# A change to a kernel

A Trainium2 kernel in Tile. Each change is traced through the code before it is run; then its result is given, and at the end why.

## The inputs

From the reference program:

~~~python
D_MODEL = 1024
BATCH = 1
SEQ = 2048
DEPTH = 1
GLA_HEADS = 4
GLA_DK = 64
GLA_DV = 128
GLA_GATE_RANK = 16
GLA_GATE_TAU = 16.0
GLA_CHUNK = 64
GLA_QK = GLA_HEADS * GLA_DK
GLA_V = GLA_HEADS * GLA_DV
ATTN_HEADS = 8
ATTN_HEAD_DIM = 64
ATTN_DIM = ATTN_HEADS * ATTN_HEAD_DIM
DILATED_PAIRS = ((128, 1), (512, 4), (2048, 16))
ATTN_BLOCK = 128
MIX_WIDTH = GLA_V + ATTN_DIM
IN_SPLITS = (GLA_QK, GLA_QK, GLA_V, GLA_V, GLA_GATE_RANK, ATTN_DIM, ATTN_DIM, ATTN_DIM)
IN_WIDTH = sum(IN_SPLITS)
D_FF = 2816
CONV_WIDTH = 3
N_MOD = 6
EPS = 1e-6
kernel_name = "hybrid_gla_dilated_attn_convffn_block"
_drawn_inputs = setup_inputs
def setup_inputs(seed: int = 0) -> dict:
    key = jax.random.key(seed)
    ks = jax.random.split(key, 17)
    f32 = jnp.float32
    L = DEPTH
    def nrm(k, shape, scale):
        return jax.random.normal(k, shape, f32) * scale
    return {
        "x": nrm(ks[0], (BATCH, SEQ, D_MODEL), 1.0),
        "c": nrm(ks[1], (BATCH, D_MODEL), 1.0),
        "w_ada": nrm(ks[2], (L, D_MODEL, N_MOD * D_MODEL), 0.5 * D_MODEL ** -0.5),
        "b_ada": nrm(ks[3], (L, N_MOD * D_MODEL), 0.02),
        "norm1_g": 1.0 + nrm(ks[4], (L, D_MODEL), 0.02),
        "w_in": nrm(ks[5], (L, D_MODEL, IN_WIDTH), D_MODEL ** -0.5),
        "gla_w_gate": nrm(ks[6], (L, GLA_GATE_RANK, GLA_QK), GLA_GATE_RANK ** -0.5),
        "gla_b_gate": nrm(ks[7], (L, GLA_QK), 0.02),
        "gla_norm_g": 1.0 + nrm(ks[8], (L, GLA_DV), 0.02),
        "q_norm_g": 1.0 + nrm(ks[9], (L, ATTN_HEAD_DIM), 0.02),
        "k_norm_g": 1.0 + nrm(ks[10], (L, ATTN_HEAD_DIM), 0.02),
        "w_out": nrm(ks[11], (L, MIX_WIDTH, D_MODEL), MIX_WIDTH ** -0.5),
        "norm2_g": 1.0 + nrm(ks[12], (L, D_MODEL), 0.02),
        "w_up": nrm(ks[13], (L, D_MODEL, 2 * D_FF), D_MODEL ** -0.5),
        "conv_w": nrm(ks[14], (L, CONV_WIDTH, 2 * D_FF), CONV_WIDTH ** -0.5),
        "conv_b": nrm(ks[15], (L, 2 * D_FF), 0.02),
        "w_down": nrm(ks[16], (L, D_FF, D_MODEL), D_FF ** -0.5),
    }
def setup_inputs(seed=0):
    import zlib
    import numpy as np
    out = dict(_drawn_inputs(seed))
    spreads = {}
    factors = {'norm1_g': 8.0,
     'gla_b_gate': 8.0,
     'gla_norm_g': 8.0,
     'q_norm_g': 8.0,
     'k_norm_g': 8.0,
     'norm2_g': 8.0,
     'conv_b': 8.0}
    for name, (base, spread) in spreads.items():
        noise = np.random.default_rng([zlib.crc32(name.encode()), seed]).standard_normal(out[name].shape)
        drawn = base * np.exp(spread * noise) if base else spread * noise
        out[name] = __import__('jax').numpy.asarray(drawn.astype(out[name].dtype))
    for name, factor in factors.items():
        out[name] = (out[name] * factor).astype(out[name].dtype)
    return out
~~~

## The kernel

This version passes the check below. Parts that the changes do not touch are left out, as marked.

~~~python
import math
from contextlib import ExitStack
import numpy as np
import concourse.bass as bass
import concourse.tile as tile
from concourse import mybir
from concourse.masks import make_identity
F32 = mybir.dt.float32
F32R = mybir.dt.float32r
U32 = mybir.dt.uint32
AF = mybir.ActivationFunctionType
ALU = mybir.AluOpType
# ... lines 13 to 15 left out
P = 128
T = 512
NCH = 4
KD = 8
NF = 22
EPS = 1e-6
BIG = 1e30
# ... lines 23 to 26 left out
ORDER = "W0 V0 q0 q1 q2 g0 q3 V1 q4 g1 q5 q6 g2 q7 g3 W1".split()
CONST_COLS = {}
TC = dict(schedule_with_timeline_sim=True)
# ... lines 30 to 43 stand in the diff
    j1, q1 = r1 // 4, r1 % 4
    j4, b4, l4 = p // 32, (p % 32) // 8, p % 8
    m = ((j1[:, None] == j4[None, :]) & (l1[:, None] == l4[None, :])).astype(np.float64)
    cols["x1"] = m
    cols["x4"] = m.T
# ... lines 49 to 56 stand in the diff
    off = 0
    arrs = []
    for n, a in cols.items():
        CONST_COLS[n] = (off, a.shape[1])
        off += a.shape[1]
        arrs.append(np.asarray(a, np.float32))
    return np.ascontiguousarray(np.concatenate(arrs, 1))
def mask_table():
    p = np.arange(P) % 32
    q = np.arange(32)
    ms = []
    for s in (16, 8, 4, 2, 1):
        same = p[:, None] // (2 * s) == q[None, :] // (2 * s)
        ms.append(same & (p[:, None] % (2 * s) < s) & (q[None, :] % (2 * s) >= s))
    return np.ascontiguousarray(np.concatenate(ms, 1).astype(np.uint32))
# ... lines 72 to 78 stand in the diff
    acc = 0.0
    done = object()
    for _ in b:
# ... lines 82 to 86 left out
    for _ in a:
# ... lines 88 to 91 left out
    for _ in b:
# ... lines 93 to 98 left out
    for _ in a:
# ... lines 100 to 103 left out
class K:
    def __init__(self, tc, A, ctx):
        self.tc, self.nc, self.A, self.ctx = tc, tc.nc, A, ctx
# ... lines 107 to 110 left out
        self.wlo = pool("wlo", 4)
        self.hp = pool("hp", 10)
# ... lines 113 to 116 left out
        self.at = pool("at", 1)
# ... lines 118 to 127 left out
    def C(self, name):
        o, n = CONST_COLS[name]
        return self.ct[:, o:o + n]
    def pa(self, name="psa"):
        return self.psa.tile([P, T], F32, name="psa")
# ... lines 133 to 137 left out
    def copy(self, out, in_):
        self.evac += 1
        if self.evac % 2:
            self.nc.scalar.copy(out, in_)
        else:
            self.nc.vector.tensor_copy(out, in_)
    def consts(self):
        nc, A = self.nc, self.A
# ... lines 146 to 148 left out
        self.mk = self.cload("masks", MASKS.shape, U32)
        self.halo = self.const.tile([P, 44, 2], F32, name="halo")
        raw = self.at.tile([P, T], F32, name="graw", tag="pt", bufs=5)
        self.gw = self.const.tile([96, 256], F32R, name="gw")
        self.tie(nc.vector.memset(raw[0:96, 0:256], 0.0), self.lastmm)
        for r in (0, 32, 64):
            self.loads.append(nc.sync.dma_start(raw[r:r + 16, 0:256], A["gla_w_gate"]))
            if r < 64:
                self.loads.append(nc.sync.dma_start(raw[r + 16:r + 17, 0:256], A["gla_b_gate"]))
        nc.vector.tensor_copy(self.gw, raw[0:96, 0:256])
        nc.vector.tensor_tensor(self.gw[32:64], raw[32:64, 0:256], self.gw[32:64].bitcast(F32), op=ALU.subtract)
        self.gB = self.cload("gla_norm_g", (P, P))
# ... lines 161 to 169 stand in the diff
        for i in range(2):
            t = self.const.tile([P, 4, P], F32, name=f"sbd{i}")
            nc.vector.memset(t, 0.0)
            self.sb.append(t)
    def scratch(self):
        d = lambda n, s: self.dr.tile(list(s), F32, name=n)
        self.D = []
        for c in range(NCH):
            self.D.append(dict(
                gq=d(f"gq{c}", [2, P, T]), gk=d(f"gk{c}", [2, P, T]), gv=d(f"gv{c}", [T, T]), rg=d(f"rg{c}", [T, T]),
                la=d(f"la{c}", [T, 256]),
                q=d(f"q{c}", [4, P, T]), qn=d(f"qn{c}", [4, P, T]), k=d(f"k{c}", [4, P, T]), kn=d(f"kn{c}", [4, P, T]), k4=d(f"k4{c}", [4, P, T]), v=d(f"v{c}", [4, T, P]),
                y=d(f"y{c}", [8, P, T]), x1=d(f"x1{c}", [8, P, T])))
    def wslot(self, src, n=1024):
        nc = self.nc
        raw = self.wraw.tile([P, 1088], F32, name="wraw")
# ... lines 186 to 188 left out
        hi = self.whi.tile([P, 1088], F32R, name="whi")
        lo = self.wlo.tile([P, 1088], F32R, name="wlo")
# ... lines 191 to 193 left out
    def wblock(self, src, k, m):
        hi, lo = self.wslot(src, k * m)
# ... lines 196 to 232 left out
    def weights(self, name, *idx, ahead=3):
# ... lines 234 to 236 left out
        key, w = self.wready[self.wpos]
# ... lines 238 to 241 left out
    def mm3(self, ps, ws, hs, first=True, shared=False):
# ... lines 243 to 249 left out
        self.hist.append((n, self.lastmm))
    def ada_setup(self):
        nc, c = self.nc, self.A["c"]
        self.cond = self.const.tile([P, 1024], F32, name="cond")
        nc.sync.dma_start(self.cond, bass.AP(tensor=c.tensor, offset=c.offset, ap=[[0, P], [1, 1024]]))
        tab = self.cload("tables", [P, sum(TABS)])
        o = np.cumsum((0,) + TABS)
        self.n1, self.n2, self.ba, self.qg, self.kg, cw, self.cb, qsc = (tab[:, o[i]:o[i + 1]] for i in range(len(TABS)))
        self.cw = cw.rearrange("p (a b) -> p a b", a=3)
        self.qgs = self.const.tile([P, 4], F32, name="qgs")
        self.kgs = self.const.tile([P, 1], F32, name="kgs")
        self.ones = self.const.tile([P, P], F32R, name="ones")
# ... lines 262 to 268 stand in the diff
        nc.vector.scalar_tensor_tensor(self.cond, th, 1.0, self.cond, op0=ALU.add, op1=ALU.mult)
        nc.vector.tensor_scalar(self.qgs, qsc, self.qg[:, 0:1], -0.5, op0=ALU.mult, op1=ALU.mult)
        nc.vector.tensor_scalar(self.kgs, self.kg, -0.5, None, op0=ALU.mult)
        self.mod = self.const.tile([P, 48], F32, name="mod")
        self.G1 = self.const.tile([P, KD], F32, name="G1")
        self.G2 = self.const.tile([P, KD], F32, name="G2")
    def tie(self, inst, to):
        self.tc.add_manual_dep(inst.ins, to.ins.name, mybir.DependencyInfo(mybir.DependencyClass.Sync, mybir.DependencyReason.DATA))
    def after(self, inst):
        self.tc.add_manual_dep(inst.ins, self.gate_ins.ins.name, mybir.DependencyInfo(mybir.DependencyClass.Sync, mybir.DependencyReason.DATA))
# ... lines 279 to 284 left out
    def ada_load(self, b, raws, q=None):
        n = 1024 // len(raws)
        for i, raw in enumerate(raws):
            (q or self.nc.sync).dma_start(raw, self.A["w_ada"][b][:, i * n:(i + 1) * n])
        return b, raws
# ... lines 290 to 292 left out
        for i, raw in enumerate(raws):
# ... lines 294 to 302 left out
    def ada_late(self):
        nc = self.nc
        parts = [(b, j) for i in (2, 4, 3, 5) for b in range(8 * i, 8 * i + KD) for j in range(2)]
        cols = lambda j: slice(j * T, (j + 1) * T)
        raws = []
        for n in range(len(parts) + 2):
            if n < len(parts):
                b, j = parts[n]
                raw = self.gp.tile([P, T], F32, name="wada", tag=("ghi", "glo")[j])
# ... lines 312 to 315 left out
            if n >= 2:
                b, j = parts[n - 2]
                raw, m = raws[n - 2], self.mod[:, b:b + 1]
                t = nc.vector.tensor_tensor_reduce(raw, raw, self.cond[:, cols(j)], 0.5, m if j else self.ba[:, b:b + 1], ALU.mult, ALU.add, m)
                self.tc.add_manual_dep(t.ins, self.lastmm.ins.name, mybir.DependencyInfo(mybir.DependencyClass.Sync, mybir.DependencyReason.DATA))
# ... lines 321 to 336 left out
    def norm_stats(self, src, step=False):
# ... lines 338 to 365 left out
        nc.scalar.activation(rstd, ms, AF.Ln, bias=self.eps)
        nc.scalar.activation(rstd, rstd, AF.Exp, scale=-0.5)
# ... lines 368 to 374 left out
    def norm_mod(self, src, rstd, G, sh, keep=False):
        return [self.norm_mod1(src(k), k, rstd, G, sh, keep) for k in range(KD)]
    def norm_mod1(self, x, k, rstd, G, sh, keep=False):
# ... lines 378 to 380 left out
        hi = self.hp.tile([P, T], F32R, name="hhi")
        nc.scalar.activation(hi, t, AF.Identity, bias=sh[:, k:k + 1])
        lo = self.hp.tile([P, T], F32R, name="hlo")
        nc.vector.scalar_tensor_tensor(lo, t, sh[:, k:k + 1], hi.bitcast(F32), op0=ALU.add, op1=ALU.subtract)
        return hi, lo
    def norm_mod0(self, x, k, rstd, G, sh):
        nc = self.nc
        nc.vector.scalar_tensor_tensor(x, x, G[:, k:k + 1], rstd, op0=ALU.mult, op1=ALU.mult)
        hi = self.hp.tile([P, T], F32R, name="hhi")
        nc.scalar.activation(x, x, AF.Identity, bias=sh[:, k:k + 1])
        nc.scalar.copy(hi, x)
        lo = self.hp.tile([P, T], F32R, name="hlo")
        nc.vector.tensor_tensor(lo, x, hi.bitcast(F32), op=ALU.subtract)
        return hi, lo
    def proj(self, c, hs, hook=None, done=()):
        nc, A, D = self.nc, self.A, self.D[c]
# ... lines 397 to 406 left out
        def qk(b):
# ... lines 408 to 414 left out
            raw = stage()
            nc.scalar.copy(raw, ps)
            ms = self.pa()
            nc.tensor.matmul(ms, self.blk, sh, start=True, stop=False)
            nc.tensor.matmul(ms, self.blk, sl, start=False, stop=True)
            nc.scalar.activation(sq, ms, AF.Ln, bias=self.eps)
            nc.scalar.activation(sq, sq, AF.Exp, scale=-0.5)
            self.newton(sq, ms, T)
            g = self.qgs[:, b:b + 1] if b < 4 else self.kgs[:, 0:1]
            nc.vector.scalar_tensor_tensor(o, raw, g, sq, op0=ALU.mult, op1=ALU.mult)
# ... lines 425 to 431 stand in the diff
                self.dq.dma_start(D["k4"][b % 4], o4)
                o16 = self.up.tile([P, T], F32, name="o16", tag="y1")
                nc.scalar.copy(o16.rearrange("p (r l) -> p r l", r=16), o.rearrange("p (l r) -> p r l", r=16))
                self.dq.dma_start(D["k"][b % 4], o16)
            yield
        def glaqk(b):
            s = stage()
            scale = 0.125 if b < 2 else 1.0
            if c == 0 and b < LEAD:
                nc.vector.tensor_tensor(s, done[b], self.rstd0, op=ALU.mult)
                nc.scalar.activation(s, s, AF.Identity, scale=scale, bias=self.shw[:, b:b + 1])
# ... lines 443 to 447 left out
        def wide(b):
            pss = [self.pg() for _ in range(4)]
            for j in range(4):
                w = self.weights("w_tokw", b, j)
                order = [(i, s) for i in range(2) for s in range(4)]
                if j == 3:
                    order.sort(key=lambda x: x[1])
                for i, s in order:
                    h, l = hs[2 * j + i]
                    tk = slice(s * P, (s + 1) * P)
                    self.mm3(pss[s], [(h[:, tk], l[:, tk])], w[i:i + 1], i == 0 and j == 0, True)
                if j < 3:
                    yield
            for s in range(4):
                off = b and put_off
                st = stage("y0" if off else None)
                if b:
                    r = stage("y1" if off else None)
                    nc.scalar.activation(st, pss[s], AF.Tanh, scale=0.5)
                    nc.scalar.copy(r, pss[s])
                    nc.vector.scalar_tensor_tensor(st, st, 1.0, r, op0=ALU.add, op1=ALU.mult)
                    heads = lambda t: t.rearrange("p (a n) -> p a n", a=4)
                    nc.vector.scalar_tensor_tensor(heads(st), heads(st), 0.5, self.gB[:, None, :].to_broadcast([P, 4, P]), op0=ALU.mult, op1=ALU.mult)
                else:
                    nc.scalar.copy(st, pss[s])
                self.dq.dma_start(D["rg" if b else "gv"][s * P:(s + 1) * P, :], st)
            if b == 1 and hook:
                hook()
            yield
        def av(b):
            n = 256 if b else 272
            w = self.weights(f"w_av{b}", 0) + self.weights(f"w_av{b}", 1, ahead=2)
            if b:
                pss = [self.pg() for _ in range(2)]
# ... lines 482 to 519 left out
    def gate(self, c, gl):
        nc = self.nc
        pt = self.pa()
        for s in range(4):
            nc.tensor.transpose(pt[0:16, s * P:(s + 1) * P], gl[:, s], self.C("id"))
# ... lines 525 to 531 left out
        for a in range(2):
# ... lines 533 to 535 left out
            if a == 0:
                self.tie(nc.scalar.preload_act_table_set("natural_log_exp_and_others"), mm)
            t = self.up.tile([P, T], F32, name="gt", tag="y1")
            nc.scalar.activation(t, ps, AF.Abs)
            nc.scalar.activation(t, t, AF.Exp, scale=-1.0)
            nc.scalar.activation(t, t, AF.Ln, bias=1.0)
# ... lines 542 to 544 left out
        for a, t in enumerate(ts):
            st = nc.sync.dma_start(self.D[c]["la"].rearrange("(a s p) n -> a p s n", a=2, s=2, p=P)[a], t.rearrange("p (s n) -> p s n", s=2))
            self.tie(st, self.lastmm)
# ... lines 548 to 554 stand in the diff
        la = t2("s16", 2)
        pr = lambda t: t.rearrange("p (h n) -> p h n", h=2)
# ... lines 557 to 565 stand in the diff
        ps = self.pa()
        for h in range(2):
            for s in range(2):
                for l in (lh, ll):
                    nc.tensor.matmul(ps[:, h * 256 + s * P:h * 256 + (s + 1) * P], l[:, s * 256 + h * P:s * 256 + (h + 1) * P], self.tri, start=l is lh, stop=l is ll)
# ... lines 571 to 573 left out
        off = []
        def scores(pair):
            for e in range(2):
                sp = self.pa()
                R = slice(64 * e, 64 * e + 64)
                for o, (kh, qh, lvl) in zip((0, 256), pair):
                    m, w = {64: ([0], 64), 32: ([0, 64], 32)}.get(lvl, ([0, 32, 64, 96], 32))
                    for n in range(4):
                        for j in m:
                            k0 = n * P + j
                            q0 = k0 + (w if lvl >= 32 else 0)
                            nc.tensor.matmul(sp[j:j + w, o + n * w:o + (n + 1) * w], kh[R, k0:k0 + w], qh[R, q0:q0 + w], start=True, stop=True)
                for o, (kh, qh, lvl) in zip((0, 256), pair):
                    src = sp[:, o:o + P].rearrange("p (n q) -> p n q", q=32)
                    if lvl == 64:
                        off.append(sp[:, o:o + 256])
                    elif lvl == 32:
                        for j in (0, 64):
                            nc.scalar.copy(a32[j:j + 32, e], src[j:j + 32])
                    elif lvl:
                        i = (16, 8, 4, 2, 1).index(lvl)
                        nc.vector.copy_predicated(av[:, e], self.mk[:, i * 32:(i + 1) * 32][:, None, :].to_broadcast([P, 4, 32]), src)
                    else:
                        nc.vector.tensor_tensor(av[:, e], src, self.C("id32")[:, None, :].to_broadcast([P, 4, 32]), op=ALU.mult)
# ... lines 598 to 608 left out
        first = (gk, gq, 0)
# ... lines 610 to 621 left out
        b4 = b.rearrange("p (n t) -> p n t", n=4)
        nc.vector.tensor_tensor(el.rearrange("p (n t) -> p n t", n=4), b4, b4[:, :, P - 1:P].to_broadcast([P, 4, P]), op=ALU.subtract)
        nc.scalar.activation(el, el, AF.Exp, scale=-1.0)
        nc.vector.tensor_tensor(el, gk, el, op=ALU.mult)
        for s in range(2):
            sb = self.sb[s]
            part = lambda t, j: t[j:j + 32].rearrange("p e (h s) q -> p e h s q", s=2)[:, :, :, s]
# ... lines 629 to 636 left out
        ps = self.pa()
        for i in range(4):
            nc.tensor.transpose(ps[:, i * P:(i + 1) * P], el[:, i * P:(i + 1) * P], self.C("id"))
# ... lines 640 to 642 left out
        ss = self.at.tile([P, 2, 4], F32, name="gss", bufs=2)
        jk = t2("pt", 5)
        os = []
        for s in range(2):
# ... lines 647 to 657 left out
            for hd in range(4):
                h, e = hd // 2, hd % 2
                r = slice(64 * e, 64 * e + 64)
                last = h * 256 + s * P + P - 1
                nc.vector.scalar_tensor_tensor(self.st[r, hd], self.st[r, hd], eb[r, last:last + 1], up[r, h * P:(h + 1) * P], op0=ALU.mult, op1=ALU.add)
            for hd in range(4):
                nc.scalar.activation(jk[:, hd * P:(hd + 1) * P], o[:, hd * P:(hd + 1) * P], AF.Square, accum_out=ss[:, s, hd:hd + 1])
            os.append(o)
            yield
        nc.scalar.activation(ss, ss, AF.Ln, bias=self.eps, scale=1.0 / P)
        nc.scalar.activation(ss, ss, AF.Exp, scale=-0.5)
        ys = []
# ... lines 670 to 676 stand in the diff
            ps = self.pa()
            for hd in range(4):
                nc.tensor.transpose(ps[:, hd * P:(hd + 1) * P], ys[s][:, hd * P:(hd + 1) * P], self.C("id"))
            st = t2("stage", 2)
            self.copy(st, ps)
            nc.sync.dma_start(D["y"][0:4].rearrange("h p n -> p h n")[:, :, (2 * a + s) * P:(2 * a + s + 1) * P], st.rearrange("p (h n) -> p h n", h=4))
        yield
    def attn_first(self, c, hp):
        nc, D = self.nc, self.D
        kt = self.at.tile([P, NCH, T], F32, name="kt", bufs=2)
        for i in range(c + 1):
            nc.sync.dma_start(kt[:, i], D[i]["k"][hp])
        qf = self.at.tile([P, T], F32, name="qf", tag="stage", bufs=2)
        nc.sync.dma_start(qf, D[c]["q"][hp])
        return kt, qf
    def attn(self, c, hp, ready):
        nc, D = self.nc, self.D
        nk = 32 * (c + 1)
        kt, qf = ready.pop() if ready else self.attn_first(c, hp)
        qn = self.at.tile([P, T], F32, name="qn", tag="pt", bufs=5)
        nc.sync.dma_start(qn, D[c]["qn"][hp])
        kw = self.at.tile([P, 13 * P], F32, name="kw", tag="kt", bufs=2)
        k4 = kw[:, 0:8 * P].rearrange("p (r w m) -> p r w m", r=4, w=2)
        k1 = kw[:, 8 * P:]
        for w in range(0 if c else 1, 2):
            nc.sync.dma_start(k4[:, :, w], D[c - 1 + w]["k4"][hp].rearrange("p (r m) -> p r m", r=4))
# ... lines 703 to 712 stand in the diff
        s16 = [self.at.tile([P, T], F32, name="s16", bufs=2) for _ in range(2)]
# ... lines 714 to 730 stand in the diff
            nc.scalar.activation(t[:, lo:hi], t[:, lo:hi], AF.Exp, bias=nm[:, hh, g, i:i + 1], scale=2.0 ** -(h + 1), accum_out=dn[:, hh, g, i:i + 1])
# ... lines 732 to 742 stand in the diff
                for i in range(4):
                    soft(*part(hh, i))
        pss = [self.pa(), self.pa()]
        for r4 in range(4):
# ... lines 747 to 753 stand in the diff
        v16 = self.at.tile([P, 16, P], F32, name="v16", tag="kt", bufs=2)
# ... lines 755 to 775 stand in the diff
        x4 = [P, 4, 4, 4]
        xm = self.at.tile(x4, F32, name="xm", bufs=2)
        nc.vector.tensor_tensor(xm, mv[:, :, None, :].to_broadcast(x4), self.C("s1")[:, None, :, None].to_broadcast(x4), op=ALU.mult)
# ... lines 779 to 787 stand in the diff
        nc.vector.tensor_tensor(f, mx, M[:, :, None, :].to_broadcast([P, 2, 3, 4]), op=ALU.subtract)
        nc.vector.tensor_tensor(f, f, slp, op=ALU.mult)
        nc.scalar.activation(f, f, AF.Exp)
        nc.vector.tensor_tensor(dn, dn, f, op=ALU.mult)
        nc.vector.tensor_reduce(M, dn.rearrange("p h g r -> p h r g"), AX.X, ALU.add)
        nc.vector.reciprocal(M, M)
        nc.vector.tensor_tensor(f, f, M[:, :, None, :].to_broadcast([P, 2, 3, 4]), op=ALU.mult)
        x2 = [P, 2, 4, 4]
# ... lines 796 to 846 stand in the diff
        for r4 in range(4):
            nc.tensor.transpose(O16[:, r4 * P:(r4 + 1) * P], acc[:, r4 * P:(r4 + 1) * P], self.C("id"))
        st = self.at.tile([P, T], F32, name="stage", bufs=2)
        nc.scalar.copy(st.rearrange("p (l j r) -> p r j l", j=4, r=4), O16.rearrange("p (r j l) -> p r j l", r=4, j=4))
        nc.vector.tensor_tensor(st.rearrange("p (l r) -> p r l", r=16), O.rearrange("p (r l) -> p r l", r=16), st.rearrange("p (l r) -> p r l", r=16), op=ALU.add)
        nc.sync.dma_start(D[c]["y"][4 + hp], st)
# ... lines 853 to 857 left out
        for hp in range(4):
            yield from self.attn(c, hp, ready)
    def outproj(self, c):
        nc, A = self.nc, self.A
        hs = []
        for k in range(KD):
# ... lines 864 to 866 left out
            if c or k > 5:
                hi, lo = (self.hp.tile([P, T], F32R, name=n) for n in ("hhi", "hlo"))
            elif k == 5:
                hi, lo = (self.up.tile([P, T], F32R, name=n, tag=n) for n in ("y0", "y1"))
            else:
                hi, lo = (self.gp.tile([P, T], F32R, name=n, tag=n) for n in ("ghi", "glo"))
# ... lines 873 to 885 left out
    def ffn(self, c):
        nc, A = self.nc, self.A
# ... lines 888 to 890 left out
        for gi, grp in enumerate(groups + [None]):
            gs = []
            if grp is not None:
                for f in grp:
# ... lines 895 to 910 left out
                    th = self.up.tile([P, T], F32, name="th", bufs=1)
# ... lines 912 to 926 left out
    def down(self, c, gj, pgs):
        nc, A = self.nc, self.A
        n = len(pgs)
        cols = 1024 // n
        defer = c < NCH - 1
        for q in range(1024 // cols):
            w = self.weights("w_down", gj * 4 + q)
            for cc in range(cols // P):
# ... lines 935 to 943 left out
                if gj == 5:
                    self.dq.dma_start(A["outT"][c, cb], x1)
                elif gj == 4 and defer:
                    self.dq.dma_start(self.D[c]["x1"][cb], x1)
                yield
    def run(self):
# ... lines 950 to 952 left out
        self.planned = False
        self.held = []
        nc = self.nc
# ... lines 956 to 974 stand in the diff
                nc.sync.dma_start(ws[k], self.A["w_ch"][FIRST[k]])
            rows.append((scale, self.ada_load(k, raws)))
        done = {b: self.pg() for b in FIRST}
# ... lines 978 to 980 left out
        sqs = [self.tmp.tile([P, T], F32, name="sq", bufs=3) for _ in range(5, KD)]
# ... lines 982 to 1003 left out
        ps = self.pa()
# ... lines 1005 to 1010 left out
        def src(c):
# ... lines 1012 to 1040 left out
        for _ in range(27):
# ... lines 1042 to 1046 left out
        for _ in chain(self.outproj(3), self.ffn(3)):
            pass
def pack_blocks(w, cols):
    Kk, N = w.shape
    return w.reshape(Kk // P, P, N // cols, cols).transpose(2, 1, 0, 3).reshape(N // cols, P, (Kk // P) * cols)
def pack_down(w):
# ... lines 1053 to 1056 left out
    return np.concatenate(out)
def pack_tok(x):
    return x.T.reshape(KD, P, NCH, T).transpose(2, 0, 1, 3)
def colv(v):
    return v.reshape(-1, P).T
def layout(x, c, w_ada, b_ada, norm1_g, w_in, gla_w_gate, gla_b_gate, gla_norm_g, q_norm_g, k_norm_g, w_out, norm2_g, w_up, conv_w, conv_b, w_down):
    w = w_in[0]
    wide = lambda a: a.reshape(4, 2, P, T).transpose(0, 2, 1, 3).reshape(4, P, 2 * T)
    half = lambda a, n: pack_blocks(a, n).reshape(-1, P, 2, 4 * n).transpose(0, 2, 1, 3)
# ... lines 1066 to 1072 stand in the diff
        w_av1=half(w[:, 2832:3088], 256)[0],
        w_tokw=np.stack([wide(w[:, 512:1024]), wide(w[:, 1024:1536])]),
        w_ch=pack_blocks(np.concatenate([w[:, 0:512], w[:, 1552:2576]], 1), P),
        gla_w_gate=gla_w_gate[0], gla_b_gate=gla_b_gate, gla_norm_g=np.broadcast_to(gla_norm_g.reshape(1, P), (P, P)),
        w_out=pack_blocks(w_out[0], P), w_up=pack_blocks(w_up[0], P), w_down=pack_down(w_down[0]),
    )
    return {n: np.ascontiguousarray(a) for n, a in arrs.items()}
def kernel(**inputs):
    import concourse.bacc as _bacc
    from concourse.bass_utils import run_bass_kernel_spmd as _run
    arrs = layout(**{n: np.asarray(a) for n, a in inputs.items()})
    nc = _bacc.Bacc("TRN2", target_bir_lowering=False, num_devices=1, dynamic_dma_scratch_size=4096)
    A = {n: nc.dram_tensor(f"in_{n}_dram", a.shape, mybir.dt.from_np(a.dtype), kind="ExternalInput").ap() for n, a in arrs.items()}
    A["outT"] = nc.dram_tensor("out_0_dram", (NCH, KD, P, T), F32, kind="ExternalOutput").ap()
# ... lines 1087 to 1092 left out
~~~

## The check

Each version is built for the chip and then run in the instruction-level simulator with its race detector on. The run must end, and the outputs must be finite and agree with the reference within bounds. A version can fail by a data race, a semaphore race, a deadlock, NaN or inf, wrong values, a read of memory that it has not written, or a refusal by the build. The simulator fills memory that was never written with NaN and refuses most reads of bytes that still belong to an earlier tile. Tile gives a tile its slot at its first write; tiles of one tag take their slots in the order in which the code first writes them, while other ready work may be reordered; a deadlock over slots is found when the kernel is built. The race detector takes semaphore waits and drains, with what follows from them, as order. Queue order serves between TensorE's matmuls and transposes, except in the row-tile case below; on another engine it does not order a compute instruction's write after an earlier compute instruction's read, whatever the distance. It also counts as data races, when nothing orders them, two engines on one PSUM bank and 32-partition quadrant, reads included; two matmuls from different row tiles of one tiling mode into one bank and quadrant; and two Pool instructions in which different Q7 cores both read or both write the same 16 partitions, the cores being counted from each operand's start partition. A wait on an engine's compute instruction covers its earlier compute instructions. Most reads of SBUF or PSUM bytes last written under another tensor's name are refused, padding included.

## Change 1, to the kernel above

~~~diff
--- before.py
+++ after.py
@@ -30,14 +30,17 @@
 def const_table():
     cols = {}
     p = np.arange(P)
-    t1 = p
-    t4 = 4 * (p % 32) + p // 32
+    half = p // 64
     def win(t, d):
-        rel = np.concatenate([t[:, None] + P - t[None, :], t[:, None] - t[None, :]], 1).astype(np.float64)
-        return np.where((rel >= 0) & (rel <= P), -d * rel, -BIG)
-    cols["b1"] = win(t1, 1)
-    rel4 = t4[:, None] + P - np.arange(2 * P)[None, :]
-    cols["b4"] = np.where((rel4 >= 0) & (rel4 <= P), -4.0 * rel4, -BIG)
+        far = np.where(half == 0, -P, 64)[:, None] + np.arange(64)[None, :]
+        mid = np.broadcast_to(np.arange(-64, 64)[None, :], (P, P))
+        rel = t[:, None] - np.concatenate([far, mid, far], 1)
+        b = np.where((rel >= 0) & (rel <= P), -float(d) * rel, -BIG)
+        return np.concatenate([b, np.where(half[:, None] == 0, -BIG, b[:, 0:64])], 1)
+    cols["b1"] = win(p, 1)
+    cols["b4"] = win(p, 4)
+    cols["h4"] = ((32 * (p % 4) + p // 4)[:, None] == p[None, :]).astype(np.float64)
+    cols["p4"] = cols["h4"].T
     rel = (p % 32)[:, None] + 96 - np.arange(P)[None, :]
     cols["b16"] = np.where(rel >= 0, -16.0 * rel, -BIG)
     r1, l1 = p % 16, p // 16
@@ -49,8 +52,6 @@
     cols["s1"] = (q1[:, None] == np.arange(4)[None, :]).astype(np.float64)
     cols["s4"] = (b4[:, None] == np.arange(4)[None, :]).astype(np.float64)
     cols["id"] = np.eye(P)
-    cols["blk"] = (p[:, None] // 64 == p[None, :] // 64) / 64.0
-    cols["tri"] = (p[:, None] <= p[None, :]) / 16.0
     cols["id32"] = ((p % 32)[:, None] == np.arange(32)[None, :]).astype(np.float64)
     slope = np.array([2.0 ** -(h + 1) for h in range(8)])
     cols["slp"] = np.broadcast_to(np.repeat(slope, 12)[None, :], (P, 96))
@@ -72,7 +73,13 @@
 def scale_table():
     h = 2 * np.arange(4)[None, :] + np.arange(P)[:, None] // 64
     return 0.125 * 2.0 ** (h + 1.0)
+def sum_table():
+    p = np.arange(P)
+    blk = (p[:, None] // 64 == p[None, :] // 64) / 64.0
+    tri = (p[:, None] <= p[None, :]) / 16.0
+    return np.ascontiguousarray(np.concatenate([blk, tri], 1).astype(np.float32))
 CONSTS = const_table()
+SUMS = sum_table()
 MASKS = mask_table()
 TABS = (KD, KD, 48, 1, 1, 132, 44, 4)
 def beside(a, na, b, nb):
@@ -161,9 +168,11 @@
         for ld in self.loads[n0:]:
             self.after(ld)
         self.blk = self.const.tile([P, P], F32R, name="blk")
-        self.tie(nc.vector.tensor_copy(self.blk, self.C("blk")), self.lastmm)
         self.tri = self.const.tile([P, P], F32R, name="tri")
-        self.tie(nc.vector.tensor_copy(self.tri, self.C("tri")), self.lastmm)
+        sums = self.at.tile([P, T], F32, name="sums", tag="pt", bufs=5)
+        self.after(nc.sync.dma_start(sums[:, 0:2 * P], A["sums"]))
+        for i, t in enumerate((self.blk, self.tri)):
+            self.tie(nc.vector.tensor_copy(t, sums[:, i * P:(i + 1) * P]), self.lastmm)
         self.st = self.const.tile([P, 4, P], F32, name="state")
         nc.vector.memset(self.st, 0.0)
         self.sb = []
@@ -262,7 +271,7 @@
         nc.vector.memset(self.ones.bitcast(F32), 1.0 / 1024)
         self.eps = self.const.tile([P, 1], F32, name="eps")
         nc.vector.memset(self.eps, EPS)
-        th = self.at.tile([P, 1024], F32, name="big", bufs=4)
+        th = self.at.tile([P, 1024], F32, name="th", tag="v4", bufs=1)
         tanh = nc.scalar.activation(th, self.cond, AF.Tanh, scale=0.5)
         pre = nc.scalar.preload_act_table_set("natural_log_exp_and_others")
         self.tc.add_manual_dep(pre.ins, tanh.ins.name, mybir.DependencyInfo(mybir.DependencyClass.Sync, mybir.DependencyReason.DATA))
@@ -425,7 +434,7 @@
             o4 = self.up.tile([P, T], F32, name="o4", tag="y0")
             self.dq.dma_start(D["qn" if b < 4 else "kn"][b % 4], o)
             if b < 4:
-                nc.vector.tensor_copy(o4.rearrange("p (r j l) -> p r j l", r=4, j=4), o.rearrange("p (l j r) -> p r j l", j=4, r=4))
+                nc.vector.tensor_copy(o4.rearrange("p (r m) -> p r m", r=4), o.rearrange("p (m r) -> p r m", r=4))
                 self.dq.dma_start(D["q"][b], o4)
             else:
                 nc.vector.tensor_copy(o4.rearrange("p (r m) -> p r m", r=4), o.rearrange("p (m r) -> p r m", r=4))
@@ -548,7 +557,6 @@
     def gla(self, c, a):
         nc, D = self.nc, self.D[c]
         t2 = lambda name, bufs=1: self.at.tile([P, T], F32, name=name, tag=name, bufs=bufs)
-        big = lambda: self.at.tile([P, 1024], F32, name="big", bufs=4)
         tk = slice(a * 256, a * 256 + 256)
         gt = self.at.tile([P, NCH, T], F32, name="kt", bufs=2)
         gq, gk, b, acc = (gt[:, i] for i in range(4))
@@ -557,9 +565,11 @@
         nc.sync.dma_start(pr(la), D["la"].rearrange("(a s p) n -> a p s n", a=2, s=2, p=P)[a])
         nc.sync.dma_start(pr(gq), D["gq"].rearrange("h p n -> p h n")[:, :, tk])
         nc.sync.dma_start(pr(gk), D["gk"].rearrange("h p n -> p h n")[:, :, tk])
-        gv, rg = big(), big()
-        for t, n in ((gv, "gv"), (rg, "rg")):
-            nc.sync.dma_start(t.rearrange("p (s n) -> p s n", s=2), D[n].rearrange("(a s p) n -> a p s n", a=2, s=2, p=P)[a])
+        gx = self.at.tile([P, 1536], F32, name="sx", bufs=2)
+        gv, rg = gx[:, 0:1024], [gx[:, 1024:1536], self.at.tile([P, T], F32, name="rg1", bufs=2)]
+        nc.sync.dma_start(gv.rearrange("p (s n) -> p s n", s=2), D["gv"].rearrange("(a s p) n -> a p s n", a=2, s=2, p=P)[a])
+        for i in range(2):
+            nc.sync.dma_start(rg[i], D["rg"][(2 * a + i) * P:(2 * a + i + 1) * P])
         lh, ll = (self.at.tile([P, T], F32R, name=n, tag="pt", bufs=5) for n in ("lh", "ll"))
         nc.scalar.copy(lh, la)
         nc.vector.tensor_tensor(ll, la, lh.bitcast(F32), op=ALU.subtract)
@@ -670,7 +680,7 @@
         for s in range(2):
             y = t2("pt", 5)
             for hd in range(4):
-                nc.vector.scalar_tensor_tensor(y[:, hd * P:(hd + 1) * P], os[s][:, hd * P:(hd + 1) * P], ss[:, s, hd:hd + 1], rg[:, s * T + hd * P:s * T + (hd + 1) * P], op0=ALU.mult, op1=ALU.mult)
+                nc.vector.scalar_tensor_tensor(y[:, hd * P:(hd + 1) * P], os[s][:, hd * P:(hd + 1) * P], ss[:, s, hd:hd + 1], rg[s][:, hd * P:(hd + 1) * P], op0=ALU.mult, op1=ALU.mult)
             ys.append(y)
         yield
         for s in range(2):
@@ -703,10 +713,21 @@
         if c:
             nc.sync.dma_start(k1[:, 0:P], D[c - 1]["kn"][hp][:, 3 * P:4 * P])
         nc.sync.dma_start(k1[:, P:], D[c]["kn"][hp])
-        v1 = self.at.tile([P, 5, P], F32, name="v1", bufs=1)
-        for b in range(-1 if c else 0, 4):
-            src = (D[c]["v"][hp, b * P:(b + 1) * P] if b >= 0 else D[c - 1]["v"][hp, 3 * P:4 * P])
-            nc.sync.dma_start(v1[:, b + 1], src)
+        v1 = self.at.tile([P, 8, P], F32, name="v1", bufs=1)
+        m1, f1 = v1[:, 0:4], v1[:, 4:8].rearrange("p i (h n) -> p i h n", h=2)
+        vc, vp = D[c]["v"][hp], D[c - 1]["v"][hp] if c else None
+        if c:
+            nc.sync.dma_start(m1[0:64, 0], vp[448:512])
+            nc.sync.dma_start(m1[64:P, 0], vc[0:64])
+        else:
+            nc.sync.dma_start(m1[:, 0], vc[0:P])
+        nc.sync.dma_start(m1[:, 1:4], vc[64:448].rearrange("(b p) n -> p b n", p=P))
+        for R, N in ((slice(0, 64), slice(0, 64)), (slice(64, P), slice(64, P))):
+            b = vc.rearrange("(b h p) n -> h p b n", h=2, p=64)[:, :, :, N]
+            nc.sync.dma_start(f1[R, 1:4, 0], b[0][:, 0:3])
+            nc.sync.dma_start(f1[R, 0 if c else 1:4, 1], b[1][:, 0 if c else 1:4])
+            if c:
+                nc.sync.dma_start(f1[R, 0, 0], vp[384:448, N])
         yield
         md = self.at.tile([P, 2, 2, 3, 4], F32, name="md", bufs=2)
         mx, dn = md[:, 0], md[:, 1]
@@ -714,17 +735,30 @@
         sg = lambda t, r4: t.rearrange("p (j r l) -> p r j l", j=4, r=4)[:, r4]
         s1 = lambda t, b: t.rearrange("p (r l) -> p l r", r=16)[:, 8 * b:8 * b + 8]
         H = [slice(0, 64), slice(64, P)]
-        def scores(q, key, z0, bias, outs, g):
+        def scores(q, key, first, bias, out, g):
             ps = [[self.pa(), self.pa()] for _ in range(2)]
-            at = lambda i, hh, z: ps[i // 2][hh][:, i % 2 * 256 + z:(i % 2 + 1) * 256]
+            at = lambda i, hh, z, n: ps[i // 2][hh][:, i % 2 * 256 + z:i % 2 * 256 + z + n]
             for i in range(4):
-                z = z0(i)
+                for z in range(2):
+                    for hh in range(2):
+                        if first(i):
+                            runs = ((0, P, P),)
+                        elif hh == z:
+                            runs = ((64, P, 64 * hh), (192 * z, 64, P - P * hh))
+                        else:
+                            runs = ((64 * z, 192, 0),)
+                        for k0, n, o in runs:
+                            nc.tensor.matmul(at(i, hh, o, n)[H[z]], q(H[hh], i, z), key(H[hh], i, k0, n), start=True, stop=True, skip_group_check=True)
+            for i in range(4):
                 for hh in range(2):
-                    nc.tensor.matmul(at(i, hh, z), q[H[hh], i * P:(i + 1) * P], key(H[hh], i, z), start=True, stop=True, skip_group_check=True)
-            for i in range(4):
-                z = z0(i)
-                for hh in range(2):
-                    TTR(outs[hh][:, i, z:], at(i, hh, z), bias[:, z:], mx[:, hh, g, i:i + 1])
+                    lo, n = span(i, hh, first)
+                    o, b = out[:, i, lo:lo + n], bias[:, 64 - 64 * hh:256 - 64 * hh]
+                    a = at(i, hh, 0, n)
+                    if first(i):
+                        o, a = (t.rearrange("p (a n) -> p a n", a=2) for t in (o, a))
+                        b = bias.rearrange("p (a n) -> p a n", n=64)[:, 2::2]
+                    TTR(o, a, b, mx[:, hh, g, i:i + 1])
+        span = lambda i, hh, first: (256 * hh, P) if first(i) else (192 * hh, 192)
         TTR = lambda out, i0, i1, acc: nc.vector.tensor_tensor_reduce(out, i0, i1, 1.0, -3.0e38, ALU.add, ALU.max, acc)
         def soft(t, hh, g, i, lo, hi):
             h = 2 * hp + hh
@@ -732,11 +766,16 @@
         nm = self.at.tile([P, 2, 3, 4], F32, name="nm", bufs=2)
         slp = self.C("slp")[:, 24 * hp:24 * hp + 24].rearrange("p (a g i) -> p a g i", a=2, g=3)
         def turn(n, b0, part, to):
-            for hh in range(2):
-                ps = self.pa()
-                for i in range(b0, 4):
-                    nc.tensor.transpose(ps[:n, i * P:(i + 1) * P], part(S[hh], i), self.C("id"))
-                self.copy(to(S[hh]), ps[:n, b0 * P:].rearrange("p (r n) -> p r n", n=P))
+            ps = self.pa()
+            for i in range(b0, 4):
+                nc.tensor.transpose(ps[:n, i * P:(i + 1) * P], part(i), self.C("id"))
+            self.copy(to, ps[:n, b0 * P:].rearrange("p (r n) -> p r n", n=P))
+        def turns(t, first):
+            for k in range(3):
+                n = slice(k * P, (k + 1) * P)
+                b0 = sum(map(first, range(4))) if k == 1 else 0
+                if b0 < 4:
+                    turn(P, b0, lambda i: t[:, i, n], t[:, b0:, n])
         def exps(g, part):
             nc.vector.scalar_tensor_tensor(nm[:, :, g], mx[:, :, g], -1.0, slp[:, :, g], op0=ALU.mult, op1=ALU.mult)
             for hh in range(2):
@@ -747,7 +786,7 @@
             for j in range(4):
                 for hh in range(2):
                     r = 4 * j + r4
-                    nc.tensor.matmul(pss[hh][32 * j:32 * j + 32, r4 * nk:(r4 + 1) * nk], qf[H[hh], 32 * (4 * r4 + j):32 * (4 * r4 + j) + 32], kt[H[hh], 0:c + 1, 32 * r:32 * r + 32], start=True, stop=True, skip_group_check=True)
+                    nc.tensor.matmul(pss[hh][32 * j:32 * j + 32, r4 * nk:(r4 + 1) * nk], qf[H[hh], P * r4 + j:P * (r4 + 1):4], kt[H[hh], 0:c + 1, 32 * r:32 * r + 32], start=True, stop=True, skip_group_check=True)
         for hh in range(2):
             for r4 in range(4):
                 TTR(s16[hh][:, r4 * nk:(r4 + 1) * nk], pss[hh][:, r4 * nk:(r4 + 1) * nk], self.C("b16")[:, P - nk:P], mx[:, hh, 0, r4:r4 + 1])
@@ -755,21 +794,31 @@
         for i in range(c + 1):
             nc.sync.dma_start(v16[32 * i:32 * i + 32], D[i]["v"][hp].rearrange("(l r) n -> l r n", r=16))
         yield
-        s4 = [self.at.tile([P, 4, 256], F32, name="big", bufs=4) for _ in range(2)]
-        sn = [self.at.tile([P, 4, 256], F32, name="big", bufs=4) for _ in range(2)]
-        z4 = lambda i: 0 if c else P
-        z1 = lambda i: 0 if (c or i) else P
-        scores(qf, lambda R, r, z: k4[R, r].rearrange("p w m -> p (w m)")[:, z:], z4, self.C("b4"), s4, 1)
+        s4, sn = (self.at.tile([P, 4, 384], F32, name="sx", bufs=2) for _ in range(2))
+        z4 = lambda i: not c
+        z1 = lambda i: not (c or i)
+        off = lambda first, i: P if first(i) else 0
+        scores(lambda R, r, z: qf[R, r * P + 64 * z:r * P + 64 * z + 64],
+               lambda R, r, k0, n: k4[R, r].rearrange("p w m -> p (w m)")[:, k0 + off(z4, r):k0 + off(z4, r) + n], z4, self.C("b4"), s4, 1)
         exps(0, lambda hh, i: (s16[hh], hh, 0, i, i * nk, (i + 1) * nk))
         yield
-        scores(qn, lambda R, b, z: k1[R, b * P + z:b * P + 256], z1, self.C("b1"), sn, 2)
-        exps(1, lambda hh, i: (s4[hh][:, i], hh, 1, i, z4(i), 256))
-        S = [(s16[hh], s4[hh], sn[hh]) for hh in range(2)]
-        v4 = self.at.tile([P, 2, 4, P], F32, name="v4", bufs=1)
-        for w in range(2 if c else 1):
-            nc.sync.dma_start(v4[:, 1 - w], D[c - w]["v"][hp].rearrange("(m r) n -> m r n", r=4))
-        yield
-        exps(2, lambda hh, i: (sn[hh][:, i], hh, 2, i, z1(i), 256))
+        scores(lambda R, b, z: qn[R, b * P + 64 * z:b * P + 64 * z + 64],
+               lambda R, b, k0, n: k1[R, b * P + k0 + off(z1, b):b * P + k0 + off(z1, b) + n], z1, self.C("b1"), sn, 2)
+        ends = lambda i, hh, first: (lambda lo, n: (lo, lo + n))(*span(i, hh, first))
+        exps(1, lambda hh, i: (s4[:, i], hh, 1, i, *ends(i, hh, z4)))
+        v4 = self.at.tile([P, 8, P], F32, name="v4", bufs=1)
+        m4, f4 = v4[:, 0:4], v4[:, 4:8].rearrange("p i (h n) -> p i h n", h=2)
+        by4 = lambda v: v.rearrange("(m r) n -> m r n", r=4)
+        if c:
+            nc.sync.dma_start(m4[0:64], by4(vp)[64:P])
+            nc.sync.dma_start(m4[64:P], by4(vc)[0:64])
+            for R, N in ((slice(0, 64), slice(0, 64)), (slice(64, P), slice(64, P))):
+                nc.sync.dma_start(f4[R, :, 0], by4(vp)[0:64, :, N])
+                nc.sync.dma_start(f4[R, :, 1], by4(vc)[64:P, :, N])
+        else:
+            nc.sync.dma_start(m4, by4(vc))
+        yield
+        exps(2, lambda hh, i: (sn[:, i], hh, 2, i, *ends(i, hh, z1)))
         if hp < 3:
             ready.append(self.attn_first(c, hp + 1))
         mv = md.rearrange("p q h g r -> p (q h) g r")[:, :, 2]
@@ -779,9 +828,12 @@
         yield
         ps = self.pa()
         nc.tensor.matmul(ps[:, 0:64], self.C("x1"), xm.rearrange("p a r b -> p (a r b)"), start=True, stop=True)
+        m4d = md.rearrange("p q h g r -> p (q h) g r")[:, :, 1]
+        nc.tensor.matmul(ps[:, 64:80], self.C("h4"), m4d, start=True, stop=True, skip_group_check=True)
         xm = self.at.tile(x4, F32, name="xm", bufs=2)
         nc.vector.tensor_tensor(xm, ps[:, 0:64].rearrange("p (a r b) -> p a r b", r=4, b=4), self.C("s4")[:, None, None, :].to_broadcast(x4), op=ALU.mult)
         nc.vector.tensor_reduce(mv, xm, AX.X, ALU.add)
+        nc.vector.tensor_copy(m4d, ps[:, 64:80].rearrange("p (a r) -> p a r", r=4))
         M = self.at.tile([P, 2, 4], F32, name="M", bufs=2)
         nc.vector.tensor_reduce(M, mx.rearrange("p h g r -> p h r g"), AX.X, ALU.max)
         f = self.at.tile([P, 2, 3, 4], F32, name="f", bufs=2)
@@ -796,51 +848,55 @@
         xm = self.at.tile(x4, F32, name="xm", bufs=2)[:, 0:2]
         nc.vector.tensor_tensor(xm, f[:, :, 2][:, :, None, :].to_broadcast(x2), self.C("s4")[:, None, :, None].to_broadcast(x2), op=ALU.mult)
         for hh in range(2):
-            for i in range(4):
-                z = 0 if c else P
-                nc.vector.tensor_scalar(s4[hh][:, i, z:], s4[hh][:, i, z:], f[:, hh, 1, i:i + 1], None, op0=ALU.mult)
-        turn(nk, 0, lambda t, i: t[0][:, i * nk:(i + 1) * nk], lambda t: t[0][:nk].rearrange("p (r n) -> p r n", n=P))
+            turn(nk, 0, lambda i: s16[hh][:, i * nk:(i + 1) * nk], s16[hh][:nk].rearrange("p (r n) -> p r n", n=P))
         yield
         ps = self.pa()
         nc.tensor.matmul(ps[:, 0:32], self.C("x4"), xm.rearrange("p a b r -> p (a b r)"), start=True, stop=True)
+        nc.tensor.matmul(ps[:, 32:40], self.C("p4"), f[:, :, 1], start=True, stop=True, skip_group_check=True)
+        nc.vector.tensor_copy(f[:, :, 1], ps[:, 32:40].rearrange("p (a r) -> p a r", r=4))
+        def scale(t, g, first):
+            for hh in range(2):
+                for i in range(4):
+                    lo, hi = ends(i, hh, first)
+                    nc.vector.tensor_scalar(t[:, i, lo:hi], t[:, i, lo:hi], f[:, hh, g, i:i + 1], None, op0=ALU.mult)
+        scale(s4, 1, z4)
         xm = self.at.tile(x4, F32, name="xm", bufs=2)[:, 0:2]
         nc.vector.tensor_tensor(xm, ps[:, 0:32].rearrange("p (a b r) -> p a b r", b=4, r=4), self.C("s1")[:, None, None, :].to_broadcast(x2), op=ALU.mult)
         nc.vector.tensor_reduce(f[:, :, 2], xm, AX.X, ALU.add)
-        for hh in range(2):
-            for i in range(4):
-                z = 0 if (c or i) else P
-                nc.vector.tensor_scalar(sn[hh][:, i, z:], sn[hh][:, i, z:], f[:, hh, 2, i:i + 1], None, op0=ALU.mult)
+        scale(sn, 2, z1)
         def weigh(out, g):
             t = self.at.tile([P, T], F32, name="pt", tag="pt", bufs=5)
             v = lambda t: t.rearrange("p (r h n) -> p r h n", r=4, h=2)
             nc.vector.tensor_tensor(v(t), v(out), f[:, :, g].rearrange("p h r -> p r h")[:, :, :, None].to_broadcast([P, 4, 2, 64]), op=ALU.mult)
             return t
         cols = lambda r4, hh: slice((2 * r4 + hh) * 64, (2 * r4 + hh + 1) * 64)
-        for z in (P, 0) if c else (P,):
-            turn(P, 0, lambda t, i: t[1][:, i, z:z + P], lambda t: t[1][:, :, z:z + P])
-        yield
-        for z in (P, 0):
-            b0 = 0 if (c or z) else 1
-            turn(P, b0, lambda t, i: t[2][:, i, z:z + P], lambda t: t[2][:, b0:, z:z + P])
+        turns(s4, z4)
+        yield
+        turns(sn, z1)
         yield
         O16 = self.pa()
         for hh in range(2):
             for r4 in range(4):
                 for j in range(4):
-                    nc.tensor.matmul(O16[32 * j:32 * j + 32, cols(r4, hh)], S[hh][0][:nk, r4 * P + 32 * j:r4 * P + 32 * j + 32], v16[:nk, 4 * j + r4, H[hh]], start=True, stop=True, skip_group_check=True)
+                    nc.tensor.matmul(O16[32 * j:32 * j + 32, cols(r4, hh)], s16[hh][:nk, r4 * P + 32 * j:r4 * P + 32 * j + 32], v16[:nk, 4 * j + r4, H[hh]], start=True, stop=True, skip_group_check=True)
         O = self.pa()
         first = [True, True]
         def add(hh, out, lhsT, rhs):
             nc.tensor.matmul(out, lhsT, rhs, start=first[hh], stop=False, skip_group_check=True)
             first[hh] = False
-        for z in (P, 0) if c else (P,):
-            for r4 in range(4):
-                for hh in range(2):
-                    add(hh, sg(O[H[hh]], r4), v4[:, z // P, r4, H[hh]], S[hh][1][:, r4, z:z + P])
-        for z in (P, 0):
-            for b in range(0 if (c or z) else 1, 4):
-                for hh in range(2):
-                    add(hh, s1(O[H[hh]], b), v1[:, b + z // P, H[hh]], S[hh][2][:, b, z:z + P])
+        o4 = lambda hh, r4: O[H[hh]].rearrange("p (j r h l) -> p r h l j", j=4, r=4, h=2)[:, r4]
+        o1 = lambda hh, b: O[H[hh]].rearrange("p (r b h l) -> p b h l r", r=16, b=4, h=2)[:, b]
+        for o, t, vm in ((o4, s4, m4), (o1, sn, m1)):
+            for i in range(4):
+                for z in range(2):
+                    for hh in range(2):
+                        add(hh, o(hh, i)[:, z], vm[:, i, H[hh]], t[:, i, 256 * hh + 64 * z:256 * hh + 64 * z + 64])
+        for o, t, vf, only in ((o4, s4, f4, z4), (o1, sn, f1, z1)):
+            for i in range(4):
+                for z in range(2):
+                    for hh in range(2):
+                        if not only(i):
+                            add(hh, o(hh, i)[:, z], vf[H[hh], i, z], t[H[hh], i, P + 64 * z:P + 64 * z + 64])
         acc = weigh(O16, 0)
         yield
         O16 = self.pa()
@@ -956,19 +1012,18 @@
         two = self.at.tile([P, 2048], F32, name="w0", tag="kt", bufs=2)
         ring = self.at.tile([P, 2048], F32, name="ring", tag="kt", bufs=2)
         ws, rows = [two[:, 0:1024], two[:, 1024:2048]], []
-        wide = lambda: self.at.tile([P, 1024], F32, name="wada", tag="big", bufs=4)
+        sx = lambda: self.at.tile([P, 1536], F32, name="sx", bufs=2)
+        s0, s1 = sx(), sx()
+        homes = [[s0[:, 0:1024]], [s1[:, 0:1024]], [self.at.tile([P, T], F32, name="rg1", bufs=2) for _ in range(2)], [s0[:, 1024:], s1[:, 1024:]],
+                 [ring[:, 0:1024]], [ring[:, 1024:]], [self.at.tile([P, 1024], F32, name="wada", tag="v4", bufs=1)], [self.wlo.tile([P, 1088], F32, name="wlo")[:, 0:1024]]]
         for k in range(KD):
-            if k < 4:
-                raw = wide()
-            else:
-                raw = ring[:, (k - 4) * 1024:(k - 3) * 1024] if k < 6 else self.at.tile([P, 1024], F32, name="wada", tag="v4", bufs=1) if k < 7 else self.wlo.tile([P, 1088], F32, name="wlo")[:, 0:1024]
-            scale = self.ada_load(KD + k, [raw], nc.gpsimd if k < 2 else None)
+            scale = self.ada_load(KD + k, homes[k], nc.gpsimd if k < 2 else None)
             if k == 0:
                 xs = self.load_x(0)
             if k < 5:
                 raws = [self.gp.tile([P, T], F32, name="wada", tag=t) for t in ("ghi", "glo")]
             else:
-                raws = [wide() if k < 7 else self.wlo.tile([P, 1088], F32, name="wlo")[:, 0:1024]]
+                raws = [sx()[:, 0:1024] if k < 7 else self.wlo.tile([P, 1088], F32, name="wlo")[:, 0:1024]]
             if k < len(FIRST):
                 if k > 1:
                     ws.append(self.whi.tile([P, 1088], F32, name="whi")[:, 0:1024])
@@ -1066,7 +1121,7 @@
     twice = lambda a: np.concatenate([a, a])[:, None]
     tabs = np.concatenate([colv(norm1_g[0]), colv(norm2_g[0]), colv(b_ada[0]), twice(q_norm_g[0]), twice(k_norm_g[0]), conv_w[0].reshape(3, 44, P).transpose(2, 0, 1).reshape(P, 132), colv(conv_b[0]), scale_table()], 1).astype(np.float32)
     arrs = dict(
-        consts=CONSTS, masks=MASKS,
+        consts=CONSTS, masks=MASKS, sums=SUMS,
         xT=pack_tok(x[0]), c=c[0], tables=tabs,
         w_ada=w_ada[0].T.reshape(48, P, 1024),
         w_av0=half(np.concatenate([w[:, 2576:2832], w[:, 1536:1552]], 1), 272)[0],
~~~

### Trace

1. The diff in its order.
- `const_table`: `b1`, `b4` become 320 columns each; `h4`, `p4` (128 each) arrive; `blk`, `tri` leave for `SUMS` [128, 256].
- `consts`: `sums` tile in tag `pt`, DMA from `A["sums"]`, two copies.
- `ada_setup`: `th` moves from tag `big` to `v4`, bufs=1.
- `proj`: the stored q is ordered (r m) instead of (r j l).
- `gla`: `gv` and half of `rg` in `sx` [128, 1536]; the other half in `rg1`.
- `attn`: `v1` is 8x128 in parts `m1`, `f1`; `scores`, `span`, `turn`, `turns` rewritten; `s4`, `sn` are single [128, 4, 384] tiles of tag `sx`; `v4` has parts `m4`, `f4`; statistics are permuted through `h4`, `p4`; output accumulation is in 64-column pieces.
- `run`: homes of the early `w_ada` rows.
- `layout`: `sums` added.

2. Constants. `win` concatenates 64 + 128 + 64 columns, then 64 more: 320. Columns 0:64 are far, 64:192 are keys -64..63, 192:256 are far again, 256:320 are -BIG for half 0 and keys 64..127 for half 1. For hh=0 the slice `64 - 64*hh:256 - 64*hh` is 64:256, [mid, far]; for hh=1 it is 0:192, [far, mid]. `sums` bytes 0:256 columns are written by DMA before the two copies read those same columns; the layout supplies [128, 256]. This closes.

3. Space. Tag `big` gave 4 x 4096 = 16384 bytes; `sx` 2 x 6144 plus `rg1` 2 x 2048 is also 16384. `v1` grows from 2560 to 4096, `v4` stays 4096. The constants change by 896 - 768 = 128 columns, 512 bytes. Growth is 2048 bytes; the total cannot be formed from the printed lines.

4. Can the startup slots deadlock? `th` shares the one `v4` slot with the row k=6. The call of `ada_setup` is in left-out lines. In the old code six `wide()` tiles used four slots of `big`, and releasing any needed `self.cond`, hence `th`; a `th` first written after them would have hung that build. The code order therefore puts `th` first, and its reader, the `scalar_tensor_tensor` on `cond`, waits for none of these rows. The third `sx()` needs `s0` free, that is rows 0 and 3, both loaded before k=5. No cycle appears.

5. Queries. `qf` now holds r*128 + m, with token 4m + r. The stride slice `P * r4 + j:P * (r4 + 1):4` takes m = j, j+4, ..., 32 values, token 16l + 4j + r4, as the key residue r = 4j + r4 wants. For j=3 the count is ceil(125/4) = 32. Closed by the arithmetic.

6. Do the score matmuls mix row tiles in one bank? Operands start at partition 0 or 64 by hh, and the bank is `ps[i // 2][hh]`. Each bank takes one row tile only; z selects the output column tile. No bank conflict among the writers.

7. Ordinary scores, c=1, i=0. For hh=0, z=0 runs are (64, 128, 0) and (0, 64, 128): keys -64..63 at columns 0:128 and keys -128..-65 at 128:192. For hh=0, z=1: (64, 192, 0): mid, then keys 64..127 at 128:192. For hh=1, z=0: (0, 192, 0): far then mid. For hh=1, z=1: (64, 128, 64) and (192, 64, 0): mid at 64:192, far at 0:64. Every column 0:192 is written for both z halves, and `a = at(i, hh, 0, n)` with n=192 reads exactly these. The bias order of step 2 matches. Last trip i=3 writes 256:448 of bank 1 and reads the same.

8. First-block scores, c=0, `scores(..., z4, ...)`, i=0. `first(0)` is `not c`, True. `runs = ((0, P, P),)`, unpacked by `for k0, n, o in runs`, gives k0=0, n=128, o=128. The key lambda adds `off(z4, r)` = 128, so it reads window columns 128:256, the current keys, which the w=1 DMA wrote. Where does the output go? `at(0, hh, 128, 128)` is columns 128:256 of `ps[0][hh]`, for both z.
 Where does the reader look? `span` gives n = 128, and `a = at(i, hh, 0, n)` is columns 0:128. The rearrange "p (a n)" with a=2 keeps those columns. The write and the read are disjoint.

9. Does another matmul fill 0:128? Trip i=1 writes 384:512 and reads 256:384. Trips i=2 and 3 repeat this in `ps[1][hh]`. The only other branches need `first(i)` False, which for c=0 with z4 never occurs. For the second call with z1 at c=0, i=0 again writes 128:256, and i=1 writes 256:448; nothing reaches 0:128. `self.pa()` is a fresh tile, so columns 0:128 hold nothing written under this tile's name: either unwritten bytes or an earlier tile's data. The Trainium skill's page PSUM — Partial Sum Buffer says that clearing `has_written` bits touches no data, so a start flag does not write these columns either. The mismatch stands.

10. Remaining places: V layouts. For c>0, `m1[0:64, 0]` is vp[448:512] and `m1[64:P, 0]` is vc[0:64]; `f1[R, 1:4, 0]` is the first half of blocks 0..2, `f1[R, ., 1]` the second half of the own block. Under c=0 `f1[:, 0]` is skipped by `only(i)`, and `f4` is wholly skipped. No unwritten read here.

11. Output. `o4`: column 128j + 32r + 16h + l is token 16(16h + l) + 4j + r, so (l j) within h runs m = 64h + 4l + j in order. `o1` likewise yields token 128b + 64h + 16l + r. The far matmuls have K=64 with row tile hh and output partitions `H[hh]`, so one quadrant never sees two row tiles of the 64-row mode. `first[hh]` starts each pair of quadrants once; later pieces overwrite clear bits, then add.

12. Permutation: `h4` maps m = 4l + j to 32j + l, the row order of the 16-dilated statistics; `p4` is its transpose. The second start in columns 64:80 clears bits but keeps the data of 0:64. `turns` skips k=1 where `b0` is 4 and starts at block 1 for z1 with c=0, so no unwritten middle block is transposed.

13. Weighing. The slot question closes, and the space total remains open but its growth is 2 KiB. The first-block score read of PSUM columns 0:128 occurs on every schedule, in the first attention pair of chunk 0, because only 128:256 is written. The forecast is that the simulator refuses this VectorE read as unwritten or another tile's bytes, before any value could be compared.

Verdict before the run: it reads memory that it has not written, or goes out of bounds (chance of passing: 3 in 100).

### Result

The version read memory that it had not written, or went out of bounds.

~~~text
RuntimeError: Attempt to read data for psum tensor psa_4204 (id: 126) accessed memory that's potentially conflicting with
  - psa_4094 (line 139, 
~~~

## Trying a fix

Steps 8 and 9 found this fault. The tile read is psa_4204 (id 126); the conflicting psa_4094 is likely the bank's earlier tenant, whose bytes remain in columns 0:128. The message is cut after "line 139". The third number of `((0, P, P),)` has to become 0.

~~~diff
--- before.py
+++ after.py
@@ -743,5 +743,5 @@
                     for hh in range(2):
                         if first(i):
-                            runs = ((0, P, P),)
+                            runs = ((0, P, 0),)
                         elif hh == z:
                             runs = ((64, P, 64 * hh), (192 * z, 64, P - P * hh))
~~~

Both z halves now write columns 0:128 of each 256-column region, which is what `at(i, hh, 0, n)` reads with n = 128. The key offset stays in `off`, so the keys are still 0..127, matching bias pieces 2 and 4 and the rows of `m1` and `m4`. No space or slot changes. The remaining risk is a second fault in the statistics or the output pieces, which this early stop would have hidden. Chance of passing: 80 in 100.

The patched version passed the check.

The pass confirms that the first-block scores are now written where they are read, and no second fault showed in this check; the patched version was not run on a chip. The patch cures the fault and gives up nothing of the change. "has to become 0" is too strong: a reader that starts at column P of each region for first blocks would match the writes too.

## Why change 1 failed

The deciding rule is the stated check: most reads of bytes that still belong to an earlier tile are refused, this VectorE read among them. Before the change one offset `z` went into `at(i, hh, z)` for both the matmul and the reader, so the two ranges could not part.

A chip would be harmed (not run). The PSUM page says that nothing resets the data and that a start flag clears only bits, so VectorE would take old contents as scores and the real scores would go unread.

The trace in hindsight. The forecast was right. Step 8 decided it, and step 9 closed the escape that another trip fills the gap. Of its two alternatives, unwritten bytes or an earlier tile's data, the message points to the second.

Step 4 rested on the left-out call of `ada_setup` and inferred that `th` comes first. Step 3 left the space total open. The pass of the patched version, which keeps both, settles these doubts for the build. The closings in steps 6, 7, 10, 11 and 12 agree with that pass.

To carry over. When a rewrite packs matmul outputs at new column offsets in a PSUM tile, compare the written and read column ranges for each branch separately, above all the first-block branch that has its own offset and its own width.
